# Decoder layer: three token mixers, memory cross-attention and convolutional feed-forward block

A Trainium2 kernel in Tile, and a series of changes to it. Each change is traced through the code, then its result is given.

The kernel normalises 512 tokens of width 1024. It runs three mixers over them: forget-gated softmax attention, a chunked gated delta rule and stick-breaking attention. Gating, memory cross-attention and a convolutional feed-forward block follow. Each weight unit of 128 × 1024 is loaded into `wraw` and split into a rounded `whi` and a residual `wlo` in F32R, and `mm3` sums three matmul terms per block into a PSUM tile of tag `d`. ScalarE does most of the copies and the table functions, VectorE most of the arithmetic, and GpSimd the affine-select masks, the block expansion and the accumulating DMA. Tiles come from pools whose tags have a fixed number of slots, and the framework orders engines and DMAs by the recorded reads and writes of each tile and frees a slot after the tile's last access.

## The inputs

The reference program's inputs, by name, type and shape:

~~~text
x: float32 [1, 512, 1024]
mem: float32 [1, 256, 1024]
norm_mix: float32 [1, 1024]
w_in: float32 [1, 1024, 8204]
fox_fbias: float32 [1, 4]
fox_qnorm: float32 [1, 128]
fox_knorm: float32 [1, 128]
gdn_conv: float32 [1, 4, 1536]
gdn_a_log: float32 [1, 4]
gdn_dt_bias: float32 [1, 4]
gdn_onorm: float32 [1, 128]
gate_bias: float32 [1, 3072]
w_oa: float32 [1, 512, 1024]
w_ob: float32 [1, 512, 1024]
w_oc: float32 [1, 512, 1024]
w_out: float32 [1, 1024, 1024]
norm_xq: float32 [1, 1024]
norm_mem: float32 [1, 1024]
w_mq: float32 [1, 1024, 512]
w_mkv: float32 [1, 1024, 1024]
mq_norm: float32 [1, 128]
mk_norm: float32 [1, 128]
w_mo: float32 [1, 512, 1024]
norm_ffn: float32 [1, 1024]
w_up: float32 [1, 1024, 5632]
ffn_conv: float32 [1, 3, 5632]
ffn_conv_b: float32 [1, 5632]
w_down: float32 [1, 2816, 1024]
~~~

## The kernel

This version passes the check below.

~~~python
import math
from contextlib import ExitStack
import numpy as np
import concourse.bass as bass
import concourse.tile as tile
from concourse import mybir
F32 = mybir.dt.float32
F32R = mybir.dt.float32r
BF16 = mybir.dt.bfloat16
AF = mybir.ActivationFunctionType
ALU = mybir.AluOpType
AX = mybir.AxisListType
P = 128
DB, MB, GB = 3, 3, 2
WB = (3, 2, 2)
FYP = (5, 10, 16)
GW = 7
DEFERRED = ("gk", "gq")
CROSS = "k0 q0 k1 q1 w0 k2 q2 w1 k3 q3 w2 w3 v"
ORDER = """K k Q q N V v R F0 p0 p1 f0 S0 p2 p3 F1 s0 e f1 F2 f2 A0 C0 l0 F3 l1 l2 S1 l3 S2 f3 s1 n0
S3 n1 n2 s2 s3 z n3 a0 y0 A1 a1 B0 y1 c0 C1 c1 y2 y3 B1 b0 b1"""
D = 1024
T = 512
KC = D // P
M = 256
DFF = 2816
NF = DFF // P
H = 4
C = 128
EPS = 1e-6
NEG = -1e30
SCALE = P ** -0.5
COLS = {}
_n = 0
for _name, _w in (("norm_mix", 8), ("norm_mem", 8), ("norm_xq", 8), ("norm_ffn", 8),
                  ("fox_q", 1), ("fox_k", 1), ("mq", 1), ("mk", 1), ("onorm", 1),
                  ("gate_bias", 24), ("gdn_conv", 48), ("ffn_conv", 132), ("ffn_conv_b", 44),
                  ("row_bias", 1), ("row_alog", 1), ("row_sign", 1), ("eps", 1)):
    COLS[_name] = _n
    _n += _w
NCOLS = _n
CONST = {}
_n = 0
for _name, _w in (("ident", P), ("tri", P), ("mask_t", P), ("blk", 4)):
    CONST[_name] = (_n, _w)
    _n += _w
NCONST = _n
UNITS = {}
_n = 0
for _name, _w in (("gk", 4), ("gq", 4), ("rows", 1), ("gv", 4), ("f", 12), ("s", 12), ("gate0", 8), ("woa", 4),
                  ("gate2", 8), ("woc", 4), ("gz", 4), ("gate1", 8), ("wob", 4),
                  ("wout", 8), ("mq", 4), ("mk", 4), ("mv", 4), ("mo", 4), ("up", 44), ("down", 22)):
    UNITS[_name] = _n
    _n += _w
NUNITS = _n
def build(nc, tc, ctx, x_t, mem_t, w, cols_d, const_d, unit_d, out_t, dbg=None):
    cp = ctx.enter_context(tc.tile_pool(name="cp", bufs=1))
    wp = ctx.enter_context(tc.tile_pool(name="wp", bufs=3))
    sp = ctx.enter_context(tc.tile_pool(name="sp", bufs=2))
    pd = ctx.enter_context(tc.tile_pool(name="pd", bufs=DB, space=bass.MemoryType.PSUM))
    pm = ctx.enter_context(tc.tile_pool(name="pm", bufs=MB, space=bass.MemoryType.PSUM))
    pg = ctx.enter_context(tc.tile_pool(name="pg", bufs=GB, space=bass.MemoryType.PSUM))
    V, S, G, PE = nc.vector, nc.scalar, nc.gpsimd, nc.tensor
    pool = {}
    def tiles_of(which, tag, bufs, shape=(T,)):
        def alloc(name, dt=F32, n=None):
            return pool[which].tile([P, *(shape if n is None else (n,))], dt, tag=tag, name=name, bufs=bufs)
        return alloc
    work = tiles_of("work", "n", 4)
    awork = tiles_of("work", "w", 8)
    vwork = tiles_of("work", "v", 2)
    gwork = tiles_of("gdn", "gw", GW)
    gkeep = tiles_of("gdn", "gk", 16)
    ftile = tiles_of("attn", "f", FYP[0])
    ytile = tiles_of("attn", "y", FYP[1])
    hquad = tiles_of("h", "h", 4, (4, T))
    xquad = tiles_of("late", "xr", 2, (4, T))
    ztile = tiles_of("cross", "z", 18)
    nwork = tiles_of("cross", "zn", 12)
    zquad = tiles_of("cross", "zq", 4, (4, T))
    hidden = tiles_of("hidden", "hid", 2 * NF)
    ptile = tiles_of("pair", "p", FYP[2])
    def dense_ps(name):
        return pd.tile([P, T], F32, tag="d", name=name)
    def misc_ps(name):
        return pm.tile([P, T], F32, tag="m", name=name)
    def gdn_ps(name):
        return pg.tile([P, T], F32, tag="g", name=name)
    def dump(name, ap):
        if dbg is not None and name in dbg:
            nc.sync.dma_start(dbg[name], ap)
    def exp_ln_tables():
        tc.keep_in_program_order(S.preload_act_table_set("natural_log_exp_and_others"))
    def in_one_go(after, tiles, func):
        with tc.issue_after(after.ins), tc.high_priority():
            for t in tiles:
                S.activation(t, t, func)
            exp_ln_tables()
    cols = cp.tile([P, NCOLS], F32, tag="cols", name="cols")
    const = cp.tile([P, NCONST], F32, tag="const", name="const")
    def col(name, i=0, lo=0, hi=P):
        return cols[lo:hi, COLS[name] + i:COLS[name] + i + 1]
    def cst(name):
        o, n = CONST[name]
        return const[:, o:o + n]
    eps = col("eps")
    gains = cols[:, COLS["fox_q"]:COLS["onorm"] + 1]
    ident = cst("ident")
    ones = cp.tile([P, P], F32, tag="ones", name="ones")
    ones_r = cp.tile([P, P], F32R, tag="ones_r", name="ones_r")
    units = {}
    def load_unit(u):
        raw = wp.tile([P, 1024], F32, tag="wraw", name=f"wraw{u}", bufs=WB[0])
        if u == 0:
            nc.sync.dma_start(raw[:, :T], w[u, :, :T])
            nc.sync.dma_start(raw[:, T:], w[u, :, T:])
        else:
            nc.sync.dma_start(raw, w[u])
        return raw
    def split_unit(u):
        raw = units.pop(u) if u in units else load_unit(u)
        hi = wp.tile([P, 1024], F32R, tag="whi", name=f"whi{u}", bufs=WB[1])
        lo = wp.tile([P, 1024], F32R, tag="wlo", name=f"wlo{u}", bufs=WB[2])
        for s in [slice(0, T), slice(T, 2 * T)] if u == 0 else [slice(0, 2 * T)]:
            S.activation(hi[:, s], raw[:, s], AF.Copy)
            V.tensor_tensor(lo[:, s], raw[:, s], hi[:, s].bitcast(F32), ALU.subtract)
        return hi, lo
    def split_unit_adding(u):
        raw = load_unit(u)
        lo = wp.tile([P, 1024], F32R, tag="wlo", name=f"wlo{u}", bufs=WB[2])
        hi = wp.tile([P, 1024], F32R, tag="whi", name=f"whi{u}", bufs=WB[1])
        S.activation(lo, raw, AF.Copy, scale=-1.0)
        G.dma_start(lo, w[u], accum_op=ALU.add)
        S.activation(hi, raw, AF.Copy)
        return hi, lo
    def split(src, alloc, name):
        hi = alloc(name + "h", F32R)
        lo = alloc(name + "l", F32R)
        S.activation(hi, src, AF.Copy)
        V.tensor_tensor(lo, src, hi.bitcast(F32), ALU.subtract)
        return hi, lo
    def split_scaled(src, hi, lo, g):
        S.activation(hi, src, AF.Copy, scale=g)
        V.scalar_tensor_tensor(lo, src, g, hi.bitcast(F32), ALU.mult, ALU.subtract)
        return hi, lo
    def mm3(ps, unit, blocks, xs, first, last):
        hi, lo = unit
        for i, (b, (xh, xl)) in enumerate(zip(blocks, xs)):
            PE.matmul(ps, hi[:, b], xh, start=first and i == 0, stop=False)
            PE.matmul(ps, hi[:, b], xl, start=False, stop=False)
        for i, (b, (xh, _)) in enumerate(zip(blocks, xs)):
            PE.matmul(ps, lo[:, b], xh, start=False, stop=last and i == len(xs) - 1)
    def block(i, n=P):
        return slice(i * P, i * P + n)
    def project(u, xs, name, n=T, split=split_unit):
        ps = dense_ps(name)
        mm3(ps[:, :n], split(u), [block(k) for k in range(KC)], xs, True, True)
        return ps
    def project_tokens(u, xs, name, nt):
        ps = [dense_ps(f"{name}{t}") for t in range(nt)]
        for g in range(4):
            hi, lo = split_unit(u + g)
            for t in range(nt):
                for q in range(2):
                    kc = 2 * g + q
                    s = slice(q * T, q * T + T)
                    b = slice(t * P, t * P + P)
                    xh, xl = xs[kc][0][:, b], xs[kc][1][:, b]
                    PE.matmul(ps[t], xh, hi[:, s], start=kc == 0, stop=False)
                    PE.matmul(ps[t], xh, lo[:, s], start=False, stop=False)
                    PE.matmul(ps[t], xl, hi[:, s], start=False, stop=kc == KC - 1)
        return ps
    def project_heads(u, ys, name, n=4):
        for g in range(n):
            unit = split_unit(u + g)
            for q in range(2):
                ps = dense_ps(f"{name}{2 * g + q}")
                mm3(ps, unit, [block(4 * q + k) for k in range(4)], ys, True, True)
                yield 2 * g + q, ps
    def rsqrt(ps, name, scale, n=T, work=work):
        a = work(name + "a", F32, n)
        b = work(name + "b", F32, n)
        S.activation(a, ps, AF.Ln, bias=eps, scale=scale)
        S.activation(a, a, AF.Exp, scale=-0.5)
        S.activation(b, a, AF.Square, scale=math.sqrt(scale))
        V.scalar_tensor_tensor(b, ps, EPS / scale, b, ALU.add, ALU.mult)
        V.scalar_tensor_tensor(a, b, -3.0, a, ALU.add, ALU.mult)
        return a
    def head_norm(src, name, scale, n=T, work=work, psum=misc_ps, light=False):
        sq = work(name + "s", F32, n)
        S.activation(sq, src, AF.Square)
        ps = psum(name + "p")
        if light:
            PE.matmul(ps[:, :n], ones, sq, start=True, stop=True)
        else:
            hi, lo = split(sq, lambda name, dt: work(name, dt, n), name)
            PE.matmul(ps[:, :n], ones_r, hi, start=True, stop=False)
            PE.matmul(ps[:, :n], ones_r, lo, start=False, stop=True)
        return rsqrt(ps[:, :n], name, scale, n, work)
    def sum_squares(tiles, name, eng, n=T):
        acc = work(name + "0", F32, n)
        S.activation(acc, tiles[0], AF.Square)
        for i, t in enumerate(tiles[1:]):
            sq = work(f"{name}{i + 1}", F32, n)
            S.activation(sq, t, AF.Square)
            eng.tensor_tensor(acc, acc, sq, ALU.add)
        return acc
    def load_mem(name, alloc):
        out = []
        for k in range(4):
            t = alloc(f"{name}{k}")
            nc.sync.dma_start(t, mem_t[:, k])
            out += [t[:, :M], t[:, M:]]
        return out
    def split_mem(tiles, name, alloc):
        out = []
        for k in range(0, KC, 2):
            hi = alloc(f"{name}h{k}", F32R)
            lo = alloc(f"{name}l{k}", F32R)
            for q in range(2):
                s = slice(q * M, q * M + M)
                out.append(split_scaled(tiles[k + q], hi[:, s], lo[:, s], col("norm_mem", k + q)))
        return out
    def open_pool(name, stack):
        pool[name] = stack.enter_context(tc.tile_pool(name=name, bufs=1))
    open_pool("h", ctx)
    open_pool("work", ctx)
    mixing = ExitStack()
    open_pool("attn", mixing)
    open_pool("pair", mixing)
    gdn_stage = ExitStack()
    open_pool("gdn", gdn_stage)
    hs = []
    for k in range(KC):
        t = ptile(f"x{k}")
        nc.sync.dma_start(t, x_t[:, k])
        hs.append(t)
        if k == 0:
            nc.sync.dma_start(cols, cols_d)
        if k in (0, 2, 5):
            u = UNITS["gk"] + len(units)
            units[u] = load_unit(u)
    nc.sync.dma_start(const, const_d)
    exp_ln_tables()
    V.tensor_scalar(gains, gains, -0.5, None, ALU.mult)
    G.memset(ones, 1.0)
    V.tensor_copy(ones_r, ones)
    xs, acc = [], None
    for k in range(KC):
        sq = work(f"xsq{k}")
        xs.append(split_scaled(hs[k], gkeep(f"xh{k}", F32R), gkeep(f"xl{k}", F32R), col("norm_mix", k)))
        S.activation(sq, hs[k], AF.Square)
        if acc is not None:
            V.tensor_tensor(sq, sq, acc, ALU.add)
        acc = sq
    ps = misc_ps("xps")
    PE.matmul(ps, ones, acc, start=True, stop=True)
    r_x = cp.tile([P, T], F32, tag="rh", name="r_x")
    V.tensor_scalar(r_x, rsqrt(ps, "rx", 1.0 / D), -0.5, None, ALU.mult)
    gl = cp.tile([P, H, 4], F32, tag="gl", name="gl")
    egl = cp.tile([P, H, 4], F32, tag="egl", name="egl")
    ident_b = cp.tile([P, P], BF16, tag="identb", name="identb")
    V.tensor_copy(ident_b, ident)
    mkt = cp.tile([P, P], BF16, tag="mkt", name="mkt")
    V.tensor_copy(mkt, cst("mask_t"))
    mkt2 = mkt[:, None, :].to_broadcast([P, 4, P])
    def v4(t):
        return t.rearrange("p (a b) -> p a b", a=4)
    def normalize():
        for k in range(KC):
            if k % 4 == 0:
                two = hquad(f"hh{k // 4}", F32R), hquad(f"hl{k // 4}", F32R)
            hi, lo = two[0][:, k % 4], two[1][:, k % 4]
            t = hs[k]
            V.scalar_tensor_tensor(t, t, col("norm_mix", k), r_x, ALU.mult, ALU.mult)
            S.activation(hi, t, AF.Copy)
            V.tensor_tensor(lo, t, hi.bitcast(F32), ALU.subtract)
            hs[k] = hi, lo
    conv = {}
    raws = {}
    def project_conv(g):
        raws[g] = []
        for h in range(H):
            u = UNITS[g] + h
            t = ytile(f"{g}u{h}")
            if g in DEFERRED:
                V.tensor_tensor(t, project(u, xs, f"{g}{h}"), r_x, ALU.mult)
            else:
                S.activation(t, project(u, hs, f"{g}{h}"), AF.Copy)
            raws[g].append(t)
    def convolve(g, base):
        conv[g] = cs = [ptile(f"{g}{h}") for h in range(H)]
        for h in range(H):
            t, c, w = raws[g][h], conv[g][h], 4 * (base + h)
            last = S.activation(c, t, AF.Copy, scale=col("gdn_conv", w + 3))
            for i in (1, 2, 3):
                V.scalar_tensor_tensor(c[:, i:], t[:, :T - i], col("gdn_conv", w + 3 - i), c[:, i:], ALU.mult, ALU.add)
        in_one_go(last, cs, AF.Silu)
    R = 96
    rh = rl = None
    rc = cp.tile([P, 4, 3, H], F32, tag="rcol", name="rcol")
    ngc = cp.tile([P, 4, H], F32, tag="ngc", name="ngc")
    beta = cp.tile([P, 4, H], F32, tag="beta", name="beta")
    bege = cp.tile([P, 4, H], F32, tag="bege", name="bege")
    tail = cp.tile([P, 4, H], F32, tag="tail", name="tail")
    def scalars():
        nonlocal rh, rl
        ps = dense_ps("rows")
        mm3(ps[:R, :], split_unit(UNITS["rows"]), [block(k, R) for k in range(KC)], hs, True, True)
        u1 = work("rows_u")
        u2 = work("rows_e")
        msk = work("rows_m")
        ncoef = cp.tile([P, 1], F32, tag="ncoef", name="ncoef")
        G.memset(msk[0:32], 1.0)
        G.memset(msk[32:64], 0.0)
        G.memset(msk[64:96], 1.0)
        G.memset(msk[64:96, 0::C], 0.0)
        V.tensor_scalar(u1[:R], ps[:R, :], col("row_bias", 0, 0, R), col("row_sign", 0, 0, R), ALU.add, ALU.mult)
        S.activation(u2[:R], u1[:R], AF.Abs)
        S.activation(u2[:R], u2[:R], AF.Exp, scale=-1.0)
        S.activation(u2[:R], u2[:R], AF.Ln, bias=1.0)
        V.scalar_tensor_tensor(u1[:R], u1[:R], 0.0, u2[:R], ALU.max, ALU.add)
        S.activation(ncoef[:R], col("row_alog", 0, 0, R), AF.Exp)
        V.tensor_scalar(u1[:R], u1[:R], ncoef[:R], -1.0, ALU.mult, ALU.mult)
        rows = work("rows")
        V.tensor_tensor_scan(rows[:R], msk[:R], u1[:R], 0.0, ALU.mult, ALU.add)
        dump("rows", rows[:R])
        rh = cp.tile([P, T], F32R, tag="rh", name="rh")
        rl = cp.tile([P, T], F32R, tag="rl", name="rl")
        S.activation(rh[:R], rows[:R], AF.Copy)
        V.tensor_tensor(rl[:R], rows[:R], rh[:R].bitcast(F32), ALU.subtract)
        ps = misc_ps("rcol")
        for t in range(4):
            PE.transpose(ps[:, t * R:t * R + R], rows[:R, t * P:t * P + P], ident[:R, :R])
        V.tensor_copy(rc, ps[:, :4 * R].rearrange("p (a b c) -> p a b c", a=4, b=3)[:, :, :, :H])
        V.tensor_scalar(ngc, rc[:, :, 2], -1.0, None, ALU.mult)
        S.activation(beta, rc[:, :, 1], AF.Exp)
        V.tensor_tensor(bege, rc[:, :, 1], rc[:, :, 2], ALU.add)
        S.activation(bege, bege, AF.Exp)
    def select(ps, kind, h, stop=True):
        sel = sp.tile([P, P], F32R, tag="sel", name=f"sel_{kind}{h}")
        def unit(r):
            return ident[:R, r:r + 1].to_broadcast([R, P])
        if kind == "-c":
            V.tensor_scalar(sel[:R], unit(h), -1.0, None, ALU.mult)
        else:
            V.tensor_copy(sel[:R], unit(64 + h))
        PE.matmul(ps, sel[:R], rh[:R], start=True, stop=False)
        PE.matmul(ps, sel[:R], rl[:R], start=False, stop=stop)
    def blocks(name):
        return gwork(name).rearrange("p (a b) -> p a b", a=16)
    comp = blocks("comp")
    prep = []
    def by_token(dst, src, c, h):
        V.tensor_tensor(v4(dst), v4(src), c[:, :, h:h + 1].to_broadcast([P, 4, P]), ALU.mult)
    def prep_head(h):
        cq, ck, cv = (conv[g][h] for g in ("gq", "gk", "gv"))
        rk = head_norm(ck, f"gkn{h}", 1.0, work=gwork, psum=gdn_ps)
        V.scalar_tensor_tensor(ck, ck, -0.5, rk, ALU.mult, ALU.mult)
        rq = head_norm(cq, f"gqn{h}", 1.0, work=gwork, psum=gdn_ps)
        V.scalar_tensor_tensor(cq, cq, -0.5 * SCALE, rq, ALU.mult, ALU.mult)
        q, k = cq, ck
        pt = gdn_ps(f"pt{h}")
        select(pt, "g", h)
        qg = gkeep(f"qg{h}")
        S.activation(qg, pt, AF.Exp)
        V.tensor_copy(gl[:, h], pt[:, C - 1::C])
        PE.matmul(v4(pt), ident_b, mkt2, start=False, stop=True, skip_group_check=True)
        et = gwork(f"et{h}")
        for t in range(4):
            s = slice(t * P, t * P + P)
            S.activation(et[:, s], pt[:, s], AF.Exp, bias=ngc[:, t, h:h + 1])
        S.activation(egl[:, h], gl[:, h], AF.Exp)
        V.tensor_tensor(tail[:, :, h], gl[:, h], rc[:, :, 2, h], ALU.subtract)
        S.activation(tail[:, :, h], tail[:, :, h], AF.Exp)
        pk = gdn_ps(f"pk{h}")
        pq = gdn_ps(f"pq{h}")
        for t in range(4):
            s = slice(t * P, t * P + P)
            PE.matmul(pk[:, s], k[:, s], k[:, s], start=True, stop=True)
            PE.matmul(pq[:, s], k[:, s], q[:, s], start=True, stop=True)
        hh = slice(4 * h, 4 * h + 4)
        at = ptile(f"at{h}")
        V.tensor_tensor(at, pk, et, ALU.mult)
        for m in range(4):
            b = slice(m * 32, m * 32 + 32)
            S.activation(comp[b, hh, :], v4(at)[b, :, b], AF.Copy)
            G.memset(v4(at)[b, :, b], 0.0)
        att = gkeep(f"att{h}")
        V.tensor_tensor(att, pq, et, ALU.mult)
        pkt = gdn_ps(f"pkt{h}")
        pvt = gdn_ps(f"pvt{h}")
        kt = gkeep(f"kt{h}")
        vb = gkeep(f"vb{h}")
        for t in range(4):
            s = slice(t * P, t * P + P)
            PE.transpose(pkt[:, s], k[:, s], ident)
            PE.transpose(pvt[:, s], cv[:, s], ident)
        S.activation(kt, pkt, AF.Copy)
        by_token(vb, pvt, beta, h)
        V.tensor_tensor(qg, q, qg, ALU.mult)
        prep.append((at, kt, vb, qg, att))
    inverse = []
    def eliminate():
        low = [ptile(f"low{f}").rearrange("p (j i) -> p j i", j=32) for f in range(2)]
        inv = gwork("inv")
        nc.scalar.dma_start(inv, unit_d)
        inv = inv.rearrange("p (i c) -> p i c", i=32)
        for f in range(2):
            s = slice(16 * f, 16 * f + 16)
            V.transpose(low[f].rearrange("p j i -> p i j"),
                        comp[:, :, None, s].to_broadcast([P, 16, 2, 16]).rearrange("p h c i -> p i h c"))
        bl = cp.tile([P, 32], F32, tag="bl", name="bl")
        V.transpose(bl, beta.rearrange("p t h -> p h t")[:, :, :, None].to_broadcast([P, H, 4, 2]))
        for f in range(2):
            V.tensor_tensor(low[f], low[f], bl[:, None, 16 * f:16 * f + 16].to_broadcast([P, 32, 16]), ALU.mult)
        for j in range(31):
            n, m = 31 - j, j // 2 + 1
            t = gwork(f"tmp{j}")[:, :n * m].rearrange("p (a b) -> p a b", a=n)
            for f in range(2):
                a, b = max(j + 1, 16 * f), 16 * f + 16
                if a < b:
                    V.tensor_tensor(t[:, a - j - 1:b - j - 1], low[f][:, j, a - 16 * f:, None].to_broadcast([P, b - a, m]),
                                    inv[:, j, None, :m].to_broadcast([P, b - a, m]), ALU.mult)
            V.tensor_tensor(inv[:, j + 1:, :m], inv[:, j + 1:, :m], t, ALU.subtract)
        xcomp = blocks("xcomp")
        ycomp = blocks("ycomp")
        inverse[:] = xcomp, ycomp
        V.transpose(xcomp.rearrange("p h (c e) -> p c h e", e=2), inv.rearrange("p i c -> p c i"))
        V.transpose(ycomp, xcomp)
    def expand(dst, src, h):
        G.tensor_tensor(dst.rearrange("p (t m c) -> p t m c", t=4, m=4),
                        src[:, 4 * h:4 * h + 4, None, :].to_broadcast([P, 4, 4, 32]),
                        cst("blk")[:, None, :, None].to_broadcast([P, 4, 4, 32]), ALU.mult)
    gdn = []
    def by_chunk(name, lhs, rhs):
        ps = gdn_ps(name)
        for t in range(4):
            s = slice(t * P, t * P + P)
            PE.matmul(ps[:, s], lhs[:, s], rhs[:, s], start=True, stop=True)
        return ps
    def invert(h):
        xcomp, ycomp = inverse
        at, kt, vb, qg, att = prep[h]
        m = gwork(f"m{h}")
        expand(m, xcomp, h)
        d = gwork(f"d{h}")
        expand(d, ycomp, h)
        by_token(m, by_chunk(f"mp{h}", at, m), beta, h)
        y = gwork(f"y{h}")
        for i in range(3):
            V.tensor_tensor(y, d, by_chunk(f"yp{h}{i}", m, y if i else d), ALU.subtract)
        dump(f"y{h}", y)
        wt = m
        pu = by_chunk(f"pu{h}", y, vb)
        by_token(y, y, bege, h)
        pw = by_chunk(f"pw{h}", kt, y)
        S.activation(vb, pu, AF.Copy)
        S.activation(wt, pw, AF.Copy)
        by_token(kt, kt, tail, h)
        gdn.append((vb, wt, qg, att, kt))
    st = [None] * H
    def scan(n):
        s = slice(n * P, n * P + P)
        sts = gwork(f"st{n}")
        vns = gwork(f"vn{n}")
        for h in range(H):
            u, wt, qg, att, kt = gdn[h]
            ps = gdn_ps(f"sc{n}{h}")
            if n:
                vn = vns[:, h * P:h * P + P]
                PE.matmul(ps[:, :P], wt[:, s], st[h], start=True, stop=True)
                V.tensor_tensor(vn, u[:, s], ps[:, :P], ALU.subtract)
                PE.matmul(ps[:, 2 * P:3 * P], st[h], qg[:, s], start=True, stop=False)
            else:
                vn = u[:, s]
            PE.matmul(ps[:, 2 * P:3 * P], vn, att[:, s], start=n == 0, stop=True)
            S.activation(qg[:, s], ps[:, 2 * P:3 * P], AF.Copy)
            if n < 3:
                PE.matmul(ps[:, P:2 * P], kt[:, s], vn, start=True, stop=True)
                s2 = sts[:, h * P:h * P + P]
                if n:
                    V.scalar_tensor_tensor(s2, st[h], egl[:, h, n:n + 1], ps[:, P:2 * P], ALU.mult, ALU.add)
                else:
                    V.tensor_copy(s2, ps[:, P:2 * P])
                st[h] = s2
    def qkv_head(u, h, name, norm, alloc):
        out = alloc(h)
        for which in range(2):
            ps = project(u + 3 * h + which, hs, f"{name}{which}{h}")
            t = out[which]
            if norm is None:
                S.activation(t, ps, AF.Copy, scale=1.0 if which else SCALE)
            else:
                S.activation(t, ps, AF.Copy)
                r = head_norm(t, f"{name}n{which}{h}", 1.0 / P)
                V.scalar_tensor_tensor(t, t, col(norm[which]), r, ALU.mult, ALU.mult)
        ps = project(u + 3 * h + 2, hs, f"{name}v{h}")
        t = vwork(f"{name}vt{h}")
        S.activation(t, ps, AF.Copy)
        ps = misc_ps(f"{name}vp{h}")
        for j in range(4):
            s = slice(j * P, j * P + P)
            PE.transpose(ps[:, s], t[:, s], ident)
        S.activation(out[2], ps, AF.Copy)
        return out
    def packed(name, kinds):
        out, half = [], None
        for i, dt in enumerate(kinds):
            a, c = awork(f"{name}{i}0", dt), awork(f"{name}{i}2", dt)
            if half is None or half[0] != dt:
                t = awork(f"{name}{i}1", dt)
                b, half = t[:, :256], (dt, t[:, 256:])
            else:
                b, half = half[1], None
            out.append([a[:, 384:], b, a[:, :384], c])
        return out
    ya = []
    fox = [None] * H
    def fox_head(h):
        fq, fk, fv = fox[h]
        pc = misc_ps(f"fc{h}")
        select(pc, "-c", h)
        dms, pts = packed(f"fd{h}", (F32, F32))
        for i, dm in enumerate(dms):
            S.activation(dm, pc[:, :P * (i + 1)], AF.Identity, bias=rc[:, i, 0, h:h + 1])
            G.affine_select(dm[:, i * P:], dm[:, i * P:], [[-1, P]], ALU.is_ge, NEG, base=0, channel_multiplier=1)
        out = misc_ps(f"fo{h}")
        for i, dm in enumerate(dms):
            n = P * (i + 1)
            q = slice(i * P, i * P + P)
            ps = misc_ps(f"fs{h}{i}")
            PE.matmul(ps[:, :n], fq[:, q], fk[:, :n], start=True, stop=True)
            V.scalar_tensor_tensor(dm, ps[:, :n], SCALE, dm, ALU.mult, ALU.add)
            mx = sp.tile([P, 2], F32, tag="mx", name=f"fm{h}{i}", bufs=4)
            V.tensor_reduce(mx[:, 0:1], dm, AX.X, ALU.max, negate=True)
            S.activation(dm, dm, AF.Exp, bias=mx[:, 0:1], accum_out=mx[:, 1:2])
            V.reciprocal(mx[:, 1:2], mx[:, 1:2])
            V.tensor_scalar(dm, dm, mx[:, 1:2], None, ALU.mult)
            ps = misc_ps(f"fT{h}{i}")
            for j in range(i + 1):
                s = slice(j * P, j * P + P)
                PE.transpose(ps[:, s], dm[:, s], ident)
            pt = pts[i]
            if i % 2:
                S.activation(pt, ps[:, :n], AF.Copy)
            else:
                V.tensor_copy(pt, ps[:, :n])
            for j in range(i + 1):
                PE.matmul(out[:, q], fv[:, j * P:j * P + P], pt[:, j * P:j * P + P], start=j == 0, stop=j == i)
        ya.append(split(out, ytile, f"ya{h}"))
    def fox_tiles(h):
        return [ftile(f"f{i}{h}") for i in range(3)]
    def fox_qkv(h):
        fox[h] = qkv_head(UNITS["f"], h, "f", ("fox_q", "fox_k"), fox_tiles)
    mixed = []
    gate = {}
    def gates(b, half):
        gate[b, half] = gs = [ptile(f"gate{b}{half}{i}") for i in range(4)]
        for i in range(4):
            m = 4 * half + i
            ps = project(UNITS[f"gate{b}"] + m, hs, f"g{b}{m}")
            last = S.activation(gs[i], ps, AF.Identity, bias=col("gate_bias", 8 * b + m))
        in_one_go(last, gs, AF.Sigmoid)
    def mix(b, wo, ys, half):
        gs = gate.pop((b, half))
        for i, ps in project_heads(UNITS[wo] + 2 * half, ys, f"{wo}{half}", 2):
            V.tensor_tensor(gs[i], gs[i], ps, ALU.mult)
            if b == 0:
                mixed.append(gs[i])
            else:
                m = 4 * half + i
                V.tensor_tensor(mixed[m], mixed[m], gs[i], ALU.add)
    tri_r = cp.tile([P, 2, P], F32R, tag="tri_r", name="tri_r")
    V.tensor_copy(tri_r[:, 0], cst("tri"))
    V.tensor_scalar(tri_r[:, 1], ones, -1.0, None, ALU.mult)
    yc = []
    stick = [None] * H
    def stick_head(h):
        sq, sk, sv = stick[h]
        e_t, h_t, a_t = (t[::-1] for t in packed(f"s{h}", (F32R, F32R, F32)))
        later = []
        for j in range(3, -1, -1):
            n = T - j * P
            ps = misc_ps(f"sz{h}{j}")[:, :n]
            PE.matmul(ps, sk[:, j * P:j * P + P], sq[:, j * P:], start=True, stop=True)
            e, eh, ef = e_t[j], h_t[j], a_t[j]
            S.activation(ef, ps, AF.Abs)
            S.activation(ef, ef, AF.Exp, scale=-1.0)
            S.activation(ef, ef, AF.Ln, bias=1.0)
            V.scalar_tensor_tensor(ef, ps, 0.0, ef, ALU.max, ALU.add)
            G.affine_select(ef[:, :P], ef[:, :P], [[1, P]], ALU.is_gt, 0.0, base=0, channel_multiplier=-1)
            S.activation(eh, ef, AF.Copy)
            V.tensor_tensor(e, ef, eh.bitcast(F32), ALU.subtract)
            PE.matmul(ps, tri_r[:, 0], eh, start=False, stop=False, skip_group_check=True)
            PE.matmul(ps, tri_r[:, 0], e, start=False, stop=not later, skip_group_check=True)
            for i, (o, lh, ll) in enumerate(later):
                o -= j * P
                PE.matmul(ps[:, o:], tri_r[:, 1], lh, start=False, stop=False, skip_group_check=True)
                PE.matmul(ps[:, o:], tri_r[:, 1], ll, start=False, stop=i == len(later) - 1, skip_group_check=True)
            later.append((j * P, eh, e))
            aj = a_t[j]
            S.activation(aj, ps, AF.Exp)
            G.affine_select(aj[:, :P], aj[:, :P], [[1, P]], ALU.is_gt, 0.0, base=0, channel_multiplier=-1)
        ps = misc_ps(f"so{h}")
        for j in range(4):
            s = slice(j * P, j * P + P)
            PE.matmul(ps[:, j * P:], sv[:, s], a_t[j], start=j == 0, stop=j == 3)
        yc.append(split(ps, ytile, f"yc{h}"))
    def stick_tiles(h):
        return [ptile(f"s{i}{h}") for i in range(3)]
    def stick_qkv(h):
        stick[h] = qkv_head(UNITS["s"], h, "s", None, stick_tiles)
    sz, yb = [], []
    def silu_gate():
        sz.extend(ftile(f"sz{h}") for h in range(H))
        for h in range(H):
            ps = project(UNITS["gz"] + h, hs, f"gz{h}")
            last = S.activation(sz[h], ps, AF.Copy)
        in_one_go(last, sz, AF.Silu)
    def delta_out(h):
        o = gdn[h][2]
        dump(f"oT{h}", o)
        r = head_norm(o, f"on{h}", 1.0 / P)
        V.tensor_tensor(r, r, sz[h], ALU.mult)
        y = vwork(f"yb{h}")
        V.scalar_tensor_tensor(y, o, col("onorm"), r, ALU.mult, ALU.mult)
        yb.append(split(y, ytile, f"yb{h}"))
    for step in ORDER.split():
        step, h = step[0], int(step[1:] or 0)
        {"p": prep_head, "F": fox_qkv, "f": fox_head, "S": stick_qkv, "s": stick_head, "n": scan,
         "e": lambda h: eliminate(), "l": invert,
         "K": lambda h: project_conv("gk"), "Q": lambda h: project_conv("gq"), "V": lambda h: project_conv("gv"),
         "k": lambda h: convolve("gk", 4), "q": lambda h: convolve("gq", 0), "v": lambda h: convolve("gv", 8),
         "N": lambda h: normalize(), "R": lambda h: scalars(), "z": lambda h: silu_gate(),
         "A": lambda h: gates(0, h), "B": lambda h: gates(1, h), "C": lambda h: gates(2, h),
         "a": lambda h: mix(0, "woa", ya, h), "b": lambda h: mix(1, "wob", yb, h), "c": lambda h: mix(2, "woc", yc, h),
         "y": delta_out}[step](h)
    gdn_stage.close()
    ms = []
    for m in range(KC):
        dump(f"mixed{m}", mixed[m])
        if m % 4 == 0:
            hi4, lo4 = hquad(f"msh{m}", F32R), hquad(f"msl{m}", F32R)
        hi, lo = hi4[:, m % 4], lo4[:, m % 4]
        S.activation(hi, mixed[m], AF.Copy)
        V.tensor_tensor(lo, mixed[m], hi.bitcast(F32), ALU.subtract)
        ms.append((hi, lo))
    mixing.close()
    open_pool("late", ctx)
    cross = ExitStack()
    open_pool("cross", cross)
    xr = []
    for i in range(2):
        t = xquad(f"xr{i}")
        nc.sync.dma_start(t, x_t[:, 4 * i:4 * i + 4])
        xr += [t[:, m] for m in range(4)]
    mem_sb = load_mem("mem_sb", ztile)
    quad = []
    def residual(ps, x_in, m, name, gain, acc, alloc):
        V.tensor_tensor(x_in, ps, x_in, ALU.add)
        sq = work(f"{name}s{m}")
        S.activation(sq, x_in, AF.Square)
        if acc is not None:
            V.tensor_tensor(sq, sq, acc, ALU.add)
        if m % 4 == 0:
            quad[:] = [alloc(f"{name}h{m}", F32R), alloc(f"{name}l{m}", F32R)]
        return split_scaled(x_in, quad[0][:, m % 4], quad[1][:, m % 4], col(gain, m)), sq
    xs_mem = split_mem(mem_sb, "mem", ztile)
    acc = sum_squares(mem_sb, "memq", V, M)
    ps = misc_ps("memps")
    PE.matmul(ps[:, :M], ones, acc, start=True, stop=True)
    for t in range(2):
        PE.matmul(ps[:, M + t:M + t + 1], acc[:, t * P:t * P + P], ones[:, 0:1], start=True, stop=True)
    r_mem = ztile("r_mem")
    V.tensor_scalar(r_mem[:, :M + 2], rsqrt(ps[:, :M + 2], "rmem", 1.0 / D, M + 2), -0.5, None, ALU.mult)
    acc = None
    xq = []
    for m in range(KC):
        ps = project(UNITS["wout"] + m, ms, f"wo{m}")
        s, acc = residual(ps, xr[m], m, "xq", "norm_xq", acc, zquad)
        dump(f"x2{m}", xr[m])
        xq.append(s)
    x2 = xr
    ps = misc_ps("xqps")
    PE.matmul(ps, ones, acc, start=True, stop=True)
    r_xq = cp.tile([P, T], F32, tag="rh", name="r_xq")
    V.tensor_scalar(r_xq, rsqrt(ps, "rxq", 1.0 / D), -0.5, None, ALU.mult)
    def memory_key(h):
        ps = project(UNITS["mk"] + h, xs_mem, f"mk{h}", M)
        if h % 2 == 0:
            mem_k.append(ztile(f"memk{h}"))
        kn = mem_k[h // 2][:, h % 2 * M:h % 2 * M + M]
        V.tensor_tensor(kn, ps[:, :M], r_mem[:, :M], ALU.mult)
        r = head_norm(kn, f"mkn{h}", 1.0 / P, M, work=nwork, light=True)
        V.scalar_tensor_tensor(kn, kn, col("mk"), r, ALU.mult, ALU.mult)
    def memory_query(h):
        ps = project(UNITS["mq"] + h, xq, f"mq{h}")
        q = ztile(f"mqT{h}")
        V.tensor_tensor(q, ps, r_xq, ALU.mult)
        r = head_norm(q, f"mqn{h}", 1.0 / P, work=nwork, light=True)
        V.scalar_tensor_tensor(q, q, col("mq"), r, ALU.mult, ALU.mult)
        qs.append(q)
    def memory_weights(h):
        halves = []
        k = mem_k[h // 2][:, h % 2 * M:h % 2 * M + M]
        for g in range(2):
            ps = misc_ps(f"msc{h}{g}").rearrange("p (a b) -> p a b", a=2)
            p = nwork(f"mp{h}{g}").rearrange("p (a b) -> p a b", a=2)
            mx = sp.tile([P, 4], F32, tag="mx", name=f"mm{h}{g}", bufs=4)
            for i in range(2):
                PE.matmul(ps[:, i], qs[h][:, (2 * g + i) * P:(2 * g + i) * P + P], k, start=True, stop=True)
            V.tensor_reduce(mx[:, 0:2], ps, AX.X, ALU.max)
            V.tensor_scalar(mx[:, 0:2], mx[:, 0:2], -SCALE, None, ALU.mult)
            for i in range(2):
                S.activation(p[:, i], ps[:, i], AF.Exp, bias=mx[:, i:i + 1], scale=SCALE, accum_out=mx[:, 2 + i:3 + i])
            V.reciprocal(mx[:, 2:4], mx[:, 2:4])
            for i in range(2):
                V.tensor_scalar(p[:, i], p[:, i], mx[:, 2 + i:3 + i], None, ALU.mult)
            ps = gdn_ps(f"mT{h}{g}").rearrange("p (a b) -> p a b", a=2)
            for i in range(2):
                for j in range(2):
                    PE.transpose(ps[:, j, i * P:i * P + P], p[:, i, j * P:j * P + P], ident)
            pt = awork(f"mpt{h}{g}")
            S.activation(pt, ps.rearrange("p a b -> p (a b)"), AF.Copy)
            halves.append(pt)
        pts.append(halves)
    def memory_values():
        for t, ps in enumerate(project_tokens(UNITS["mv"], xs_mem, "mv", 2)):
            v = vwork(f"memv{t}")
            S.activation(v, ps, AF.Copy, scale=r_mem[:, M + t:M + t + 1])
            mem_v.append(v)
    mem_k, mem_v, qs, pts = [], [], [], []
    for step in CROSS.split():
        {"k": memory_key, "q": memory_query, "w": memory_weights, "v": lambda h: memory_values()}[step[0]](int(step[1:] or 0))
    ym = []
    for h in range(H):
        ps = dense_ps(f"mo{h}")
        for g in range(2):
            for j in range(2):
                PE.matmul(ps[:, g * 256:g * 256 + 256], mem_v[j][:, h * P:h * P + P], pts[h][g][:, j * 256:j * 256 + 256],
                          start=j == 0, stop=j == 1)
        ym.append(split(ps, ztile, f"ym{h}"))
    acc = None
    x3, xf = x2, []
    for m, ps in project_heads(UNITS["mo"], ym, "wmo"):
        s, acc = residual(ps, x2[m], m, "xf", "norm_ffn", acc, hquad)
        dump(f"x3{m}", x3[m])
        xf.append(s)
    ps = misc_ps("xfps")
    PE.matmul(ps, ones, acc, start=True, stop=True)
    r_f = cp.tile([P, T], F32, tag="rl", name="r_f")
    V.tensor_scalar(r_f, rsqrt(ps, "rf", 1.0 / D), -0.5, None, ALU.mult)
    cross.close()
    open_pool("hidden", ctx)
    hid = []
    for m in range(NF):
        ab = []
        for z in range(2):
            j = m + NF * z
            ps = project(UNITS["up"] + 2 * m + z, xf, f"up{j}", split=split_unit_adding)
            u = awork(f"u{j}")
            V.tensor_tensor(u, ps, r_f, ALU.mult)
            c = awork(f"uc{j}")
            S.activation(c, u, AF.Identity, bias=col("ffn_conv_b", j), scale=col("ffn_conv", 3 * j + 2))
            for s in (1, 2):
                V.scalar_tensor_tensor(c[:, s:], u[:, :T - s], col("ffn_conv", 3 * j + 2 - s), c[:, s:], ALU.mult, ALU.add)
            ab.append(c)
        S.activation(ab[0], ab[0], AF.Silu)
        V.tensor_tensor(ab[1], ab[0], ab[1], ALU.mult)
        hid.append(split(ab[1], hidden, f"hid{m}"))
    unit = None
    for m in range(KC):
        ps = dense_ps(f"dn{m}")
        k = 0
        while k < NF:
            c = m * NF + k
            if c % 8 == 0:
                unit = split_unit_adding(UNITS["down"] + c // 8)
            n = min(8 - c % 8, NF - k)
            mm3(ps, unit, [block(c % 8 + i) for i in range(n)], hid[k:k + n], k == 0, k + n == NF)
            k += n
        o = awork(f"out{m}")
        V.tensor_tensor(o, ps, x3[m], ALU.add)
        nc.sync.dma_start(out_t[m], o)
def constants():
    i = np.arange(P)
    c = np.zeros((P, NCONST), np.float32)
    def put(name, a):
        o = CONST[name][0]
        c[:, o:o + P] = a
    put("ident", np.eye(P))
    put("tri", np.where(i[:, None] >= i[None, :], -1.0, 0.0))
    put("mask_t", np.where(i[None, :] >= i[:, None], 0.0, NEG))
    o = CONST["blk"][0]
    c[:, o:o + 4] = i[:, None] // 32 == np.arange(4)[None, :]
    return c
def unit_columns():
    i = np.arange(P)
    return (np.arange(32)[None, :, None] == 2 * np.arange(16)[None, None, :] + (i % 2)[:, None, None]).reshape(P, T).astype(np.float32)
def layout(inputs):
    f = np.float32
    g = {k: np.asarray(v) for k, v in inputs.items()}
    def tiles(a, n):
        k, m = a.shape
        t = a.reshape(k // P, P, m // P, P).transpose(2, 0, 1, 3).reshape(-1, 8, P, P)
        t = t.transpose(0, 2, 1, 3).reshape(-1, P, 1024)
        assert t.shape[0] == n, t.shape
        return t
    def tokens(a):
        return a.reshape(4, 2, P, 512).transpose(0, 2, 1, 3).reshape(4, P, 1024)
    def by_head(a):
        return tiles(a, 12).reshape(3, H, P, 1024).transpose(1, 0, 2, 3).reshape(12, P, 1024)
    wi = g["w_in"][0]
    w = np.empty((NUNITS, P, 1024), f)
    def put(name, t):
        w[UNITS[name]:UNITS[name] + t.shape[0]] = t
    put("mk", tiles(g["w_mkv"][0][:, :512], 4))
    put("mv", tokens(g["w_mkv"][0][:, 512:]))
    put("gq", tiles(wi[:, 1540:2052], 4))
    put("gk", tiles(wi[:, 2052:2564], 4))
    put("gv", tiles(wi[:, 2564:3076], 4))
    put("gz", tiles(wi[:, 3084:3596], 4))
    put("f", by_head(wi[:, :1536]))
    put("s", by_head(wi[:, 3596:5132]))
    for b in range(3):
        put(f"gate{b}", tiles(wi[:, 5132 + 1024 * b:5132 + 1024 * (b + 1)], 8))
    put("woa", tiles(g["w_oa"][0], 4))
    put("wob", tiles(g["w_ob"][0], 4))
    put("woc", tiles(g["w_oc"][0], 4))
    put("wout", tiles(g["w_out"][0], 8))
    put("mq", tiles(g["w_mq"][0], 4))
    put("mo", tiles(g["w_mo"][0], 4))
    up = tiles(g["w_up"][0], 44)
    put("up", up.reshape(2, NF, P, 1024).transpose(1, 0, 2, 3).reshape(44, P, 1024))
    put("down", tiles(g["w_down"][0], 22))
    ws = np.zeros((P, KC, P), f)
    for r, c in ((0, 1536), (32, 3076), (64, 3080)):
        ws[:, :, r:r + 4] = wi[:, c:c + 4].reshape(KC, P, 4).transpose(1, 0, 2)
    put("rows", ws.reshape(1, P, 1024))
    cols = np.zeros((P, NCOLS), f)
    def pc(name, a):
        a = a.reshape(-1, P).T
        cols[:, COLS[name]:COLS[name] + a.shape[1]] = a
    for n in ("norm_mix", "norm_mem", "norm_xq", "norm_ffn", "gate_bias", "ffn_conv_b"):
        pc(n, g[n][0])
    pc("fox_q", g["fox_qnorm"][0])
    pc("fox_k", g["fox_knorm"][0])
    pc("mq", g["mq_norm"][0])
    pc("mk", g["mk_norm"][0])
    pc("onorm", g["gdn_onorm"][0])
    pc("gdn_conv", g["gdn_conv"][0].reshape(4, 12, P).transpose(1, 0, 2))
    pc("ffn_conv", g["ffn_conv"][0].reshape(3, 44, P).transpose(1, 0, 2))
    o = COLS["row_bias"]
    cols[0:4, o] = g["fox_fbias"][0]
    cols[64:68, o] = g["gdn_dt_bias"][0]
    cols[64:68, COLS["row_alog"]] = g["gdn_a_log"][0]
    o = COLS["row_sign"]
    cols[0:64, o] = -1.0
    cols[64:96, o] = 1.0
    cols[:, COLS["eps"]] = EPS
    x_t = np.ascontiguousarray(g["x"][0].T.reshape(KC, P, T).transpose(1, 0, 2))
    mem_t = np.ascontiguousarray(g["mem"][0].T.reshape(4, 2, P, M).transpose(2, 0, 1, 3).reshape(P, 4, T))
    return {"x_t": x_t, "mem_t": mem_t, "w": w, "cols": cols, "const": constants(), "unit": unit_columns()}
def kernel(**inputs):
    import concourse.bacc as bacc
    from concourse.bass_utils import run_bass_kernel_spmd
    arrays = layout(inputs)
    nc = bacc.Bacc("TRN2", target_bir_lowering=False, num_devices=1)
    args = [nc.dram_tensor(n, a.shape, F32, kind="ExternalInput").ap() for n, a in arrays.items()]
    out = nc.dram_tensor("out", (KC, P, T), F32, kind="ExternalOutput").ap()
    with tile.TileContext(nc, schedule_with_timeline_sim=True) as tc, ExitStack() as ctx:
        build(nc, tc, ctx, *args, out)
    r = run_bass_kernel_spmd(nc, [arrays], core_ids=[0])
    o = np.asarray(r.results[0]["out"]).reshape(D, T)
    return np.ascontiguousarray(o.T)[None]
~~~

## The check

Each version is built for the chip and then run in the instruction-level simulator with its race detector on. The run must end, and the outputs must be finite and agree with the reference within bounds. A version can fail by a data race (a PSUM bank conflict among them), a semaphore race, a deadlock, NaN or inf, wrong values, a read of memory that it has not written, or a refusal by the build. The simulator fills memory that was never written with NaN and refuses most reads of bytes that still belong to an earlier tile. Tile gives a tile its slot at its first write; tiles of one tag take their slots in the order in which the code first writes them, while other ready work may be reordered; a deadlock over slots is found when the kernel is built.

## Change 1, to the kernel above

~~~diff
--- before.py
+++ after.py
@@ -758,7 +758,7 @@
         ab = []
         for z in range(2):
             j = m + NF * z
-            ps = project(UNITS["up"] + 2 * m + z, xf, f"up{j}", split=split_unit_adding)
+            ps = project(UNITS["up"] + 2 * m + z, xf, f"up{j}")
             u = awork(f"u{j}")
             V.tensor_tensor(u, ps, r_f, ALU.mult)
             c = awork(f"uc{j}")
~~~

The up-projection loop now calls `project` with its default `split_unit`, so `lo` comes from a VectorE subtraction instead of an accumulating DMA; the down projection keeps `split_unit_adding`. Two things are to be checked: whether `wlo` holds `raw` minus the rounded `hi` before `mm3` reads it, and whether the `wraw`, `whi` and `wlo` slots rotate without a cycle through `dense_ps` and `awork` tiles.

`split_unit` loads `raw` with `nc.sync.dma_start(raw, w[u])`, since no up unit is 0 or left in `units`. ScalarE rounds it into `hi` by `S.activation(hi[:, s], raw[:, s], AF.Copy)`. VectorE reads `raw` and `hi[:, s].bitcast(F32)` and writes `lo`, with one `s` covering all 1024 columns. The recorded accesses put waits on the load before both readers, on `hi` before the subtraction, and on `hi` and `lo` before the matmuls. `mm3` therefore reads `raw` minus the value stored in `hi`.

Each unit takes one slot of `wraw` (3), `whi` (2) and `wlo` (2). The subtraction ends the use of `raw`; the 24 matmuls of `mm3` end that of `hi` and `lo`. The matmuls need one of three `dense_ps` slots, which `V.tensor_tensor(u, ps, r_f, ALU.mult)` frees. That write needs one of 8 `awork` slots, four per `m`, freed by the convolution, the product and the split into `hidden`, where 2 × 22 tiles have 44 slots. Every wait points to an earlier unit, so no cycle closes.

Verdict: it passes the check.

Result: the version passed the check.

## Change 2, to the kernel above

~~~diff
--- before.py
+++ after.py
@@ -776,7 +776,7 @@
         while k < NF:
             c = m * NF + k
             if c % 8 == 0:
-                unit = split_unit_adding(UNITS["down"] + c // 8)
+                unit = split_unit(UNITS["down"] + c // 8)
             n = min(8 - c % 8, NF - k)
             mm3(ps, unit, [block(c % 8 + i) for i in range(n)], hid[k:k + n], k == 0, k + n == NF)
             k += n
~~~

The down projection now prepares its weight units with `split_unit`, which subtracts `hi` from `raw` on VectorE, while the up projection keeps `split_unit_adding`. Two things are to be checked: whether a `unit` shared by two successive `dn` groups keeps its `whi` and `wlo` slots until its last `mm3`, and whether `lo` equals `raw` minus the rounded `hi` when read.

With `c = m * NF + k`, `NF` = 22 and eight blocks to a unit, 8 × 22 = 176 blocks fill exactly 22 units. `dn0` reads 8, 8 and 6 blocks. The third unit's last 2 blocks are read by `dn1` at `k` = 0, where `c % 8` is 6, so `unit` still names the same `hi` and `lo`. A slot is released only after every recorded reader, and `dn1`'s first `mm3` is one of them. That `mm3` needs one of three `dense_ps` slots, and older ones are freed by `V.tensor_tensor(o, ps, x3[m], ALU.add)`, which needs no later unit. The next unit uses the second `whi` and `wlo` slots. The shared unit keeps its bytes and blocks nothing.

For `lo`, ScalarE writes `hi` from `raw`, and VectorE subtracts `hi[:, s].bitcast(F32)` from `raw[:, s]` over all 1024 columns, because `u` is not 0. The subtraction waits for the load and for `hi`, and the matmuls wait for the subtraction. The residual is complete when it is read.

Verdict: it passes the check.

Result: the version passed the check.

## Change 3, to the kernel above

~~~diff
--- before.py
+++ after.py
@@ -127,11 +127,11 @@
         return hi, lo
     def split_unit_adding(u):
         raw = load_unit(u)
+        hi = wp.tile([P, 1024], F32R, tag="whi", name=f"whi{u}", bufs=WB[1])
         lo = wp.tile([P, 1024], F32R, tag="wlo", name=f"wlo{u}", bufs=WB[2])
-        hi = wp.tile([P, 1024], F32R, tag="whi", name=f"whi{u}", bufs=WB[1])
-        S.activation(lo, raw, AF.Copy, scale=-1.0)
-        G.dma_start(lo, w[u], accum_op=ALU.add)
         S.activation(hi, raw, AF.Copy)
+        S.activation(lo, hi.bitcast(F32), AF.Copy, scale=-1.0)
+        G.dma_start(lo, raw, accum_op=ALU.add)
         return hi, lo
     def split(src, alloc, name):
         hi = alloc(name + "h", F32R)
~~~

`split_unit_adding` now writes `hi` first, fills `lo` with the negated `hi`, and lets the accumulating DMA add `raw` from SBUF instead of `w[u]` from DRAM. Two things are to be checked: whether the DMA's add into `lo` is ordered after the negated copy and before `mm3`, and whether `raw` keeps its `wraw` slot until that DMA has read it.

`S.activation(hi, raw, AF.Copy)` rounds `raw` into F32R. `S.activation(lo, hi.bitcast(F32), AF.Copy, scale=-1.0)` flips the sign of a value already rounded, so `lo` starts as minus `hi`. `G.dma_start(lo, raw, accum_op=ALU.add)` reads and writes `lo`, so it is recorded as dependent on that copy, and the matmuls of `mm3` that read `lo` are recorded as dependent on the DMA. The Trainium skill (DMA: Bandwidth & Descriptors) confines accumulation and casts to GpSimd's DMAs and says that data has landed once the full semaphore increment has arrived. The queue here is `G` and the waits are on completion, so `mm3` reads `raw` minus `hi`.

`raw` now has two readers, the `hi` copy and the accumulating DMA. Its `wraw` slot passes to the unit three places later only when both are done. The DMA itself waits for the load of `raw` and for `lo`, whose `wlo` slot is freed by the matmuls of the unit two places earlier. Those matmuls need nothing from the current unit, so `raw` is kept long enough and no wait turns back.

Verdict: it passes the check.

Result: the version passed the check.

## Change 4, on top of change 3

~~~diff
--- before.py
+++ after.py
@@ -152,9 +152,9 @@
             PE.matmul(ps, lo[:, b], xh, start=False, stop=last and i == len(xs) - 1)
     def block(i, n=P):
         return slice(i * P, i * P + n)
-    def project(u, xs, name, n=T, split=split_unit):
+    def project(u, xs, name, n=T):
         ps = dense_ps(name)
-        mm3(ps[:, :n], split(u), [block(k) for k in range(KC)], xs, True, True)
+        mm3(ps[:, :n], split_unit(u), [block(k) for k in range(KC)], xs, True, True)
         return ps
     def project_tokens(u, xs, name, nt):
         ps = [dense_ps(f"{name}{t}") for t in range(nt)]
@@ -758,7 +758,7 @@
         ab = []
         for z in range(2):
             j = m + NF * z
-            ps = project(UNITS["up"] + 2 * m + z, xf, f"up{j}", split=split_unit_adding)
+            ps = project(UNITS["up"] + 2 * m + z, xf, f"up{j}")
             u = awork(f"u{j}")
             V.tensor_tensor(u, ps, r_f, ALU.mult)
             c = awork(f"uc{j}")
~~~

`project` loses its `split` parameter and always calls `split_unit`, so the up projection takes the VectorE subtraction while the down projection keeps `split_unit_adding`. Two things are to be checked: whether every remaining call of `project` matches the new signature, and whether the `wraw`, `whi` and `wlo` slots pass from `split_unit` to `split_unit_adding` in first-write order without a cycle.

The keyword `split=` appears at one call only, the up projection, and the diff removes it there. The calls for `gk`, `gq`, `gv`, the heads of `f` and `s`, the gates, `gz`, `wout` and `mq` pass `u, xs, name`. The call for `mk` passes `M` as the fourth positional argument, which is still `n`. Inside `project`, `split_unit` is a function of the enclosing `build`. Every call matches `project(u, xs, name, n=T)`.

The 44 up units and then the 22 down units are written in that order in all three tags. The first down unit takes the `wraw` slot of the third-last up unit, freed by its VectorE subtraction, and the `whi` and `wlo` slots of the second-last, freed by its 24 matmuls. Those matmuls need a `dense_ps` slot, which the product with `r_f` frees, and that product writes an `awork` slot that an earlier `m` step releases. No down unit can take a slot ahead of the last up unit. The hand-over depends on earlier work alone, so no cycle forms.

Verdict: it passes the check.

Result: the version passed the check.

## Change 5, on top of change 4

~~~diff
--- before.py
+++ after.py
@@ -14,7 +14,7 @@
 DB, MB, GB = 3, 3, 2
 WB = (3, 2, 2)
 FYP = (5, 10, 16)
-GW = 7
+GW = 8
 DEFERRED = ("gk", "gq")
 CROSS = "k0 q0 k1 q1 w0 k2 q2 w1 k3 q3 w2 w3 v"
 ORDER = """K k Q q N V v R F0 p0 p1 f0 S0 p2 p3 F1 s0 e f1 F2 f2 A0 C0 l0 F3 l1 l2 S1 l3 S2 f3 s1 n0
@@ -124,14 +124,6 @@
         for s in [slice(0, T), slice(T, 2 * T)] if u == 0 else [slice(0, 2 * T)]:
             S.activation(hi[:, s], raw[:, s], AF.Copy)
             V.tensor_tensor(lo[:, s], raw[:, s], hi[:, s].bitcast(F32), ALU.subtract)
-        return hi, lo
-    def split_unit_adding(u):
-        raw = load_unit(u)
-        hi = wp.tile([P, 1024], F32R, tag="whi", name=f"whi{u}", bufs=WB[1])
-        lo = wp.tile([P, 1024], F32R, tag="wlo", name=f"wlo{u}", bufs=WB[2])
-        S.activation(hi, raw, AF.Copy)
-        S.activation(lo, hi.bitcast(F32), AF.Copy, scale=-1.0)
-        G.dma_start(lo, raw, accum_op=ALU.add)
         return hi, lo
     def split(src, alloc, name):
         hi = alloc(name + "h", F32R)
@@ -776,7 +768,7 @@
         while k < NF:
             c = m * NF + k
             if c % 8 == 0:
-                unit = split_unit_adding(UNITS["down"] + c // 8)
+                unit = split_unit(UNITS["down"] + c // 8)
             n = min(8 - c % 8, NF - k)
             mm3(ps, unit, [block(c % 8 + i) for i in range(n)], hid[k:k + n], k == 0, k + n == NF)
             k += n
~~~

`GW` goes from 7 to 8, `split_unit_adding` is deleted, and the down projection uses `split_unit`. Two things are to be checked: whether the `gdn` pool with eight `gw` slots fits in a partition beside the `cp`, `wp`, `sp`, `h`, `work`, `attn` and `pair` pools, and whether a `unit` spanning two `dn` groups keeps its `whi` and `wlo` slots until its last `mm3`.

A `tiles_of` tile of shape `(T,)` takes 512 × 4 bytes, 2 KiB per partition. Before `open_pool("gdn", gdn_stage)` the open pools are `wp` with (3 + 2 + 2) × 4 = 28 KiB, `h` with 4 × 8 = 32, `work` with (4 + 8 + 2) × 2 = 28, `attn` with (5 + 10) × 2 = 30 and `pair` with 16 × 2 = 32, together 150 KiB. The tags of `cp` add 10,072 bytes and those of `sp` 1,088 before padding, which makes 160.9 KiB.

The Trainium skill (SBUF — State Buffer) gives about 208 KiB usable per partition: 224 active less 16 of DMA scratch. At most 47.1 KiB are left. `gdn` asks for (8 + 16) × 2 = 48 KiB, and none of the other pools closes before the `ORDER` loop ends. The pool has no place.

The shared unit is in order: its `hi` and `lo` slots stay held until the next `dn` group's first `mm3` has read them, with a second slot in each tag. The build stops at the `gdn` pool regardless.

Verdict: the build refuses it.

Result: the version was refused by the build.

~~~text
ValueError: Not enough space for pool "gdn" with 48 kb per partition, max_allocated=0 in MemoryType.SB. There was 46.8125 kb per partition left
  Pool allocated at kernel.py:217
  line 864, in kernel: with tile.TileContext(nc, schedule_with_timeline_sim=True) as tc, ExitStack() as ctx:
~~~

## Change 6, on top of change 4

~~~diff
--- before.py
+++ after.py
@@ -14,7 +14,7 @@
 DB, MB, GB = 3, 3, 2
 WB = (3, 2, 2)
 FYP = (5, 10, 16)
-GW = 7
+GW = 6
 DEFERRED = ("gk", "gq")
 CROSS = "k0 q0 k1 q1 w0 k2 q2 w1 k3 q3 w2 w3 v"
 ORDER = """K k Q q N V v R F0 p0 p1 f0 S0 p2 p3 F1 s0 e f1 F2 f2 A0 C0 l0 F3 l1 l2 S1 l3 S2 f3 s1 n0
@@ -124,14 +124,6 @@
         for s in [slice(0, T), slice(T, 2 * T)] if u == 0 else [slice(0, 2 * T)]:
             S.activation(hi[:, s], raw[:, s], AF.Copy)
             V.tensor_tensor(lo[:, s], raw[:, s], hi[:, s].bitcast(F32), ALU.subtract)
-        return hi, lo
-    def split_unit_adding(u):
-        raw = load_unit(u)
-        hi = wp.tile([P, 1024], F32R, tag="whi", name=f"whi{u}", bufs=WB[1])
-        lo = wp.tile([P, 1024], F32R, tag="wlo", name=f"wlo{u}", bufs=WB[2])
-        S.activation(hi, raw, AF.Copy)
-        S.activation(lo, hi.bitcast(F32), AF.Copy, scale=-1.0)
-        G.dma_start(lo, raw, accum_op=ALU.add)
         return hi, lo
     def split(src, alloc, name):
         hi = alloc(name + "h", F32R)
@@ -776,7 +768,7 @@
         while k < NF:
             c = m * NF + k
             if c % 8 == 0:
-                unit = split_unit_adding(UNITS["down"] + c // 8)
+                unit = split_unit(UNITS["down"] + c // 8)
             n = min(8 - c % 8, NF - k)
             mm3(ps, unit, [block(c % 8 + i) for i in range(n)], hid[k:k + n], k == 0, k + n == NF)
             k += n
~~~

`GW` goes from 7 to 6, `split_unit_adding` is deleted, and the down projection uses `split_unit`. Two things are to be checked: whether a `unit` spanning two `dn` groups keeps its `whi` and `wlo` slots until its last `mm3`, and whether six `gw` slots cover all tiles live together in `invert` and `scan`, including `xcomp`, `ycomp` and each head's `wt`.

Six down units span two `dn` groups, beginning with blocks 16 to 23: six for `dn0`, two for `dn1`. Their `whi` and `wlo` slots are released after the second group's `mm3`, and that group has its own `dense_ps` slot. This place holds.

`eliminate` leaves `xcomp` and `ycomp` in two `gw` slots, and `expand` reads both in each `invert`. `invert` writes `m`, `d` and `y`. Since `wt = m` is read by `scan` for `n` = 1 to 3, each `m` stays held. `l1` needs 2 + 2 + `d` + `y` = 6. In `l2`, `xcomp`, `ycomp`, three `m` tiles and `d` hold all six when `V.tensor_tensor(y, d, by_chunk(f"yp{h}{i}", m, y if i else d), ALU.subtract)` must first write `y`.

`d` is released only after the last of the three subtractions on this line. `xcomp` and `ycomp` wait for `l3`, which must first write head 3's `m` and `d`. The `m` tiles wait for `scan(3)`, whose state lies in `sts` tiles. All of these are first written after `y` in the same tag. No holder can release, so the circle is closed.

Verdict: it deadlocks.

Result: the version deadlocked.

~~~text
DeadlockException: Deadlock detected!
Tile y2_2623 (needed by I-2629, InstTensorTensor from kernel.py::444) is waiting for a slot of tag 'gw' of pool 'gdn' (bufs=6); all of that tag's slots are held by d2_2615, m0_2387, m1_2570, m2_2613, xcomp_1787, ycomp_1788.
Tile gate213_4135 (needed by I-4263, InstActivation from kernel.py::555) is waiting for a slot of tag 'p' of pool 'pair' (bufs=16); all of that tag's slots are held by at3_1421, gate000_2113, gate001_2114, gate002_2115, gate003_2116, gate010_3695, gate011_3696, gate012_3697, gate013_3698, gate100_3900, gate101_3901, gate102_3902, gate103_3903, gate210_4132, gate211_4133, gate212_4134.
Tile woc12_4311 (needed by I-4312, InstMatmult from kernel.py::141) is waiting for a slot of tag 'd' of pool 'pd' (bufs=3); all of that tag's slots are held by g27_4232, woc10_4275, woc11_4290.
[cut]
~~~

## Change 7, on top of change 4

~~~diff
--- before.py
+++ after.py
@@ -127,11 +127,11 @@
         return hi, lo
     def split_unit_adding(u):
         raw = load_unit(u)
+        lo = wp.tile([P, 1024], F32R, tag="wlo", name=f"wlo{u}", bufs=WB[2])
         hi = wp.tile([P, 1024], F32R, tag="whi", name=f"whi{u}", bufs=WB[1])
-        lo = wp.tile([P, 1024], F32R, tag="wlo", name=f"wlo{u}", bufs=WB[2])
+        S.activation(lo, raw, AF.Copy, scale=-1.0)
+        G.dma_start(lo, w[u], accum_op=ALU.add)
         S.activation(hi, raw, AF.Copy)
-        S.activation(lo, hi.bitcast(F32), AF.Copy, scale=-1.0)
-        G.dma_start(lo, raw, accum_op=ALU.add)
         return hi, lo
     def split(src, alloc, name):
         hi = alloc(name + "h", F32R)
~~~

`split_unit_adding`, now used only by the down projection, again fills `lo` with negated `raw`, adds `w[u]` from DRAM by accumulating DMA, and then writes `hi`. Two things are to be checked: whether the negated copy rounds to exactly minus `hi`, so that `lo` becomes the residual, and whether the DMA's add is ordered between that copy and the `mm3` reads of `lo`.

`S.activation(lo, raw, AF.Copy, scale=-1.0)` and `S.activation(hi, raw, AF.Copy)` read the same `raw` on the same engine, apply the same function and write the same dtype, F32R. The factor -1.0 changes only the sign bit. If the rounding acts on the magnitude alone, the first copy stores minus what the second stores in `hi`; the kernel above relies on these same three lines and passes the check. Adding `w[u]`, the same bytes that `load_unit` put into `raw`, turns `lo` into the residual.

`G.dma_start(lo, w[u], accum_op=ALU.add)` reads and writes `lo`, so it waits for the negated copy. The matmuls that read `lo[:, b]` wait for the DMA's completion. The `hi` copy touches neither `lo` nor the DMA's source, and no line writes `w`. `raw` has two readers, both ScalarE copies, after which its `wraw` slot is free. `lo` holds one of two `wlo` slots until the last `mm3` that uses the unit, including one in the next `dn` group. No other access falls between the copy, the add and the reads.

Verdict: it passes the check.

Result: the version passed the check.

## Change 8, on top of change 4

~~~diff
--- before.py
+++ after.py
@@ -14,7 +14,7 @@
 DB, MB, GB = 3, 3, 2
 WB = (3, 2, 2)
 FYP = (5, 10, 16)
-GW = 7
+GW = 8
 DEFERRED = ("gk", "gq")
 CROSS = "k0 q0 k1 q1 w0 k2 q2 w1 k3 q3 w2 w3 v"
 ORDER = """K k Q q N V v R F0 p0 p1 f0 S0 p2 p3 F1 s0 e f1 F2 f2 A0 C0 l0 F3 l1 l2 S1 l3 S2 f3 s1 n0
@@ -127,11 +127,11 @@
         return hi, lo
     def split_unit_adding(u):
         raw = load_unit(u)
+        lo = wp.tile([P, 1024], F32R, tag="wlo", name=f"wlo{u}", bufs=WB[2])
         hi = wp.tile([P, 1024], F32R, tag="whi", name=f"whi{u}", bufs=WB[1])
-        lo = wp.tile([P, 1024], F32R, tag="wlo", name=f"wlo{u}", bufs=WB[2])
+        S.activation(lo, raw, AF.Copy, scale=-1.0)
+        G.dma_start(lo, w[u], accum_op=ALU.add)
         S.activation(hi, raw, AF.Copy)
-        S.activation(lo, hi.bitcast(F32), AF.Copy, scale=-1.0)
-        G.dma_start(lo, raw, accum_op=ALU.add)
         return hi, lo
     def split(src, alloc, name):
         hi = alloc(name + "h", F32R)
~~~

`GW` goes from 7 to 8, and `split_unit_adding` again fills `lo` with negated `raw` and adds `w[u]` from DRAM before writing `hi`. Two things are to be checked: whether the accumulating DMA is ordered between the negated copy and the `mm3` reads of `lo`, and whether the `gdn` pool with eight `gw` slots fits beside the other SBUF pools open with it.

`S.activation(lo, raw, AF.Copy, scale=-1.0)` writes `lo`; `G.dma_start(lo, w[u], accum_op=ALU.add)` reads and rewrites it; the matmuls of `mm3` read it. These three accesses of one tile are recorded in code order, so the DMA waits for the copy and the matmuls wait for the DMA's completion. `w` is an input that no line writes. This place holds.

`GW` sets the slots of tag `gw`, each 512 × 4 bytes = 2 KiB per partition. With 16 slots of `gk`, the `gdn` pool now needs (8 + 16) × 2 = 48 KiB. It opens while `wp` (28 KiB), `h` (32), `work` (28), `attn` (30) and `pair` (32) are open, 150 KiB together, beside 10,072 bytes of `cp` and 1,088 of `sp` without padding.

The Trainium skill (SBUF — State Buffer) leaves about 208 of 224 KiB after the DMA scratch. Subtracting 160.9 gives at most 47.1 KiB, less than 48. The line `open_pool("gdn", gdn_stage)` asks for a region that does not exist, so the kernel cannot be built.

Verdict: the build refuses it.

Result: the version was refused by the build.

~~~text
ValueError: Not enough space for pool "gdn" with 48 kb per partition, max_allocated=0 in MemoryType.SB. There was 46.8125 kb per partition left
  Pool allocated at kernel.py:225
  line 872, in kernel: with tile.TileContext(nc, schedule_with_timeline_sim=True) as tc, ExitStack() as ctx:
~~~

## Change 9, on top of change 4

~~~diff
--- before.py
+++ after.py
@@ -124,14 +124,6 @@
         for s in [slice(0, T), slice(T, 2 * T)] if u == 0 else [slice(0, 2 * T)]:
             S.activation(hi[:, s], raw[:, s], AF.Copy)
             V.tensor_tensor(lo[:, s], raw[:, s], hi[:, s].bitcast(F32), ALU.subtract)
-        return hi, lo
-    def split_unit_adding(u):
-        raw = load_unit(u)
-        hi = wp.tile([P, 1024], F32R, tag="whi", name=f"whi{u}", bufs=WB[1])
-        lo = wp.tile([P, 1024], F32R, tag="wlo", name=f"wlo{u}", bufs=WB[2])
-        S.activation(hi, raw, AF.Copy)
-        S.activation(lo, hi.bitcast(F32), AF.Copy, scale=-1.0)
-        G.dma_start(lo, raw, accum_op=ALU.add)
         return hi, lo
     def split(src, alloc, name):
         hi = alloc(name + "h", F32R)
@@ -776,7 +768,7 @@
         while k < NF:
             c = m * NF + k
             if c % 8 == 0:
-                unit = split_unit_adding(UNITS["down"] + c // 8)
+                unit = split_unit(UNITS["down"] + c // 8)
             n = min(8 - c % 8, NF - k)
             mm3(ps, unit, [block(c % 8 + i) for i in range(n)], hid[k:k + n], k == 0, k + n == NF)
             k += n
~~~

`split_unit_adding` is deleted and the down projection prepares its units with `split_unit`, so all weight residuals come from VectorE subtractions. Two things are to be checked: whether a `unit` spanning two `dn` groups keeps its `whi` and `wlo` slots until its last `mm3`, and whether no call of `split_unit_adding` remains and `lo` equals `raw` minus the rounded `hi`.

The `dn` groups start at `c` = 0, 22, 44, 66, 88, 110, 132 and 154, which leave remainders 0, 6, 4, 2, 0, 6, 4, 2 modulo 8. Six groups therefore begin inside a unit, and `unit` keeps naming its `hi` and `lo`. Their slots are released after the last recorded matmul, in the second group. The next unit uses the other of two `whi` and `wlo` slots, and the one after it waits. The second group's first matmul needs one of three `dense_ps` slots; an older one is freed by the add into `o`, whose `awork` slot is freed by the output DMA. Nothing waits on a later unit, so the slots are held long enough without a cycle.

In the version it starts from, `project` already calls `split_unit`, and the down loop was the only caller of `split_unit_adding`; the diff changes that call. `split_unit` writes `hi` on ScalarE, and VectorE subtracts `hi[:, s].bitcast(F32)` from `raw[:, s]`. Recorded dependences order load, copy, subtraction and matmul. The name is gone from all code and `lo` is the residual.

Verdict: it passes the check.

Result: the version passed the check.
